# A change to a kernel

A Trainium2 kernel in raw Bass. Each change is traced through the code before it is run; then its result is given, and at the end why.

## The inputs

From the reference program:

~~~python
D_MODEL = 1024
BATCH = 1
SEQ = 256
DEPTH = 1
CHUNK = 64
D_CONV = 3 * D_MODEL // 4
CONV_WIDTH = 31
D_SSM = D_MODEL // 4
SSM_GROUP = 16
N_SSM_GROUPS = D_SSM // SSM_GROUP
SSM_STATE = 64
D_IN = 2 * D_CONV + D_SSM + 2 * D_MODEL
N_EXPERTS = 32
TOP_K = 4
D_FF_EXPERT = D_MODEL
SWIGLU_LIMIT = 7.0
SWIGLU_ALPHA = 1.702
MOE_BLOCK = 256
NORM_EPS = 1e-6
kernel_name = "hybrid_conformer_s5_moe_block"
_drawn_inputs = setup_inputs
def setup_inputs(seed: int = 0) -> dict:
    key = jax.random.key(seed)
    ks = jax.random.split(key, 32)
    f32 = jnp.float32
    L, D, G, P, H = DEPTH, D_MODEL, N_SSM_GROUPS, SSM_STATE, SSM_GROUP
    E, F = N_EXPERTS, D_FF_EXPERT
    def nrm(k, shape, scale):
        return jax.random.normal(k, shape, f32) * scale
    log_step = jax.random.uniform(ks[9], (L, G), f32, math.log(1e-3), math.log(1e-1))
    a_re = -0.5 + nrm(ks[7], (L, G, P), 0.01)
    a_im = math.pi * jnp.arange(P, dtype=f32)[None, None, :] + nrm(ks[8], (L, G, P), 0.01)
    return {
        "x": nrm(ks[0], (BATCH, SEQ, D), 1.0),
        "norm_mix_g": 1.0 + nrm(ks[1], (L, D), 0.05),
        "w_in": nrm(ks[2], (L, D, D_IN), D ** -0.5),
        "conv_w": nrm(ks[3], (L, CONV_WIDTH, D_CONV), CONV_WIDTH ** -0.5),
        "conv_b": nrm(ks[4], (L, D_CONV), 0.02),
        "conv_ln_g": 1.0 + nrm(ks[5], (L, D_CONV), 0.05),
        "conv_ln_b": nrm(ks[6], (L, D_CONV), 0.02),
        "w_conv_out": nrm(ks[10], (L, D_CONV, D), D_CONV ** -0.5),
        "ssm_a_re": a_re,
        "ssm_a_im": a_im,
        "ssm_log_step": log_step,
        "ssm_b_re": nrm(ks[11], (L, G, P, H), (2 * H) ** -0.5),
        "ssm_b_im": nrm(ks[12], (L, G, P, H), (2 * H) ** -0.5),
        "ssm_c_re": nrm(ks[13], (L, G, H, P), (2 * P) ** -0.5),
        "ssm_c_im": nrm(ks[14], (L, G, H, P), (2 * P) ** -0.5),
        "ssm_d": nrm(ks[15], (L, D_SSM), 1.0),
        "w_ssm_glu": nrm(ks[16], (L, D_SSM, D_SSM), D_SSM ** -0.5),
        "b_ssm_glu": nrm(ks[17], (L, D_SSM), 0.02),
        "w_ssm_out": nrm(ks[18], (L, D_SSM, D), D_SSM ** -0.5),
        "w_out": nrm(ks[19], (L, D, D), D ** -0.5),
        "norm_ffn_g": 1.0 + nrm(ks[20], (L, D), 0.05),
        "w_router": nrm(ks[21], (L, D, E), D ** -0.5),
        "b_router": nrm(ks[22], (L, E), 0.01),
        "w_gate_up": nrm(ks[23], (L, E, D, 2 * F), D ** -0.5),
        "b_gate_up": nrm(ks[24], (L, E, 2 * F), 0.02),
        "w_down": nrm(ks[25], (L, E, F, D), F ** -0.5),
        "b_down": nrm(ks[26], (L, E, D), 0.02),
        "norm_final_g": 1.0 + nrm(ks[27], (D,), 0.05),
    }
def setup_inputs(seed=0):
    import zlib
    import numpy as np
    out = dict(_drawn_inputs(seed))
    spreads = {}
    factors = {'conv_ln_b': 2.916,
     'ssm_a_re': 64.0,
     'b_ssm_glu': 7.726,
     'b_gate_up': 5.38,
     'b_down': 6.171,
     'ssm_a_im': 2.75,
     'ssm_b_re': 4.07,
     'ssm_b_im': 5.884,
     'ssm_c_re': 3.614,
     'ssm_c_im': 3.244}
    for name, (base, spread) in spreads.items():
        noise = np.random.default_rng([zlib.crc32(name.encode()), seed]).standard_normal(out[name].shape)
        drawn = base * np.exp(spread * noise) if base else spread * noise
        out[name] = __import__('jax').numpy.asarray(drawn.astype(out[name].dtype))
    for name, factor in factors.items():
        out[name] = (out[name] * factor).astype(out[name].dtype)
    return out
~~~

## The kernel

This version passes the check below. Parts that the changes do not touch are left out, as marked.

~~~python
# ... lines 1 to 3 stand in the diff
from contextlib import ExitStack
F32 = mybir.dt.float32
BF16 = mybir.dt.bfloat16
I32 = mybir.dt.int32
U32 = mybir.dt.uint32
ALU = mybir.AluOpType
ACT = mybir.ActivationFunctionType
AX = mybir.AxisListType
D = 1024
T = 256
TT = T // 128
KD = D // 128
DC = 768
KC = DC // 128
W = 31
DS = 256
G, P, H = 16, 64, 16
ST = G * P // 128
E = 32
TOPK = 4
FF = 1024
CAP = 64
MORE = T // CAP - 1
EPS = 1e-6
CH = 2048
SLOTS = 24
PER = 12
# ... lines 31 to 35 left out
C2 = float(np.float32(np.round((TWO_PI - C1) * 2 ** 20) / 2 ** 20))
# ... lines 37 to 43 stand in the diff
MORE_STEPS = MORE * BLOCK_STEPS + AGAIN_STEPS
def build(nc, x, norm_mix_g, w_in, conv_w, conv_b, conv_ln_g, conv_ln_b, w_conv_out,
# ... lines 46 to 48 left out
    with ExitStack() as ctx:
        def sb(name, shape, dt=F32):
            return ctx.enter_context(nc.sbuf_tensor(name, shape, dt))
        def sem(name):
            return ctx.enter_context(nc.semaphore(name))
        ring = sb("ring", [128, SLOTS * CH])
        def at(slot, n, off=0):
            return ring[:, slot * CH + off:slot * CH + off + n]
        def grid(ap, *dims):
            names = "abcd"[:len(dims)]
            sizes = {c: d for c, d in zip(names[1:], dims[1:])}
            return ap.rearrange(f"p ({' '.join(names)}) -> p {' '.join(names)}", **sizes)
# ... lines 61 to 76 left out
        PADT = T + W - 1
        vT = grid(at(21, KC * PADT), KC, PADT)
        silu = grid(at(21, KC * T), KC, T)
        conv = grid(at(22, KC * T), KC, T)
# ... lines 81 to 87 left out
        gffn = at(19, D)
        lg = grid(at(20, 64, 1280), TT, E)
        sel = grid(at(20, 256, 1344), TT * TOPK, E)
        mask = grid(at(20, 64, 1600), TT, E)
        v8 = grid(at(20, 16, 1664), TT, 8)
# ... lines 93 to 101 stand in the diff
        area = sb("area", [128, 3584])
        hT = grid(area[:, 0:2048], KD, T)
        uT = grid(area[:, 2048:2560], 2, T)
        q_pool = grid(area[:, 2560:3072], 2, T)
        ones_1, diag = area[:, 2560:2688], grid(area[:, 2688:2944], TT, 128)
        rstd_all = area[:, 3072:3328]
        sig_a = grid(area[:, 3072:3584], 2, T)
        mean, rstdc = area[:, 3072:3328], area[:, 3328:3584]
# ... lines 110 to 115 stand in the diff
        rank = sb("rank", [128, TT, E + 1])
# ... lines 117 to 123 stand in the diff
        nums = sb("nums", [1, 2 * E + 1], I32)
# ... lines 125 to 127 left out
        taps = grid(late[:, 54:54 + KC * W], KC, W)
# ... lines 129 to 142 left out
        bank = [ctx.enter_context(nc.psum_tensor(f"bank{i}", [128, 512], F32)) for i in range(8)]
        p_ls, p_g, p_cb, p_lg, p_lb = par[:, 0:8], par[:, 8:16], par[:, 16:22], par[:, 22:28], par[:, 28:34]
# ... lines 145 to 147 left out
        top_sum, neg_top = sm[:, 8:10], sm[:, 10:12]
# ... lines 149 to 160 left out
        wout_in = sem("wout_in")
# ... lines 162 to 168 stand in the diff
        consts = sem("consts")
# ... lines 170 to 218 left out
        x1_sq = sem("x1_sq")
        var_h = sem("var_h")
        std_h = sem("std_h")
        h_ready = sem("h_ready")
# ... lines 223 to 227 left out
        probs = sem("probs")
        mask_ready = sem("mask_ready")
        cum_pe = sem("cum_pe")
# ... lines 231 to 237 stand in the diff
        h_pe = sem("h_pe")
        h_row = sem("h_row")
        hT_pe = sem("hT_pe")
        h_T = sem("h_T")
        chunk_used = sem("chunk_used")
        g_clip = sem("g_clip")
        g_sig = sem("g_sig")
        act_ready = sem("act_ready")
        spT_pe = sem("spT_pe")
        spT_sb = sem("spT_sb")
        aT_pe = sem("aT_pe")
        a_T = sem("a_T")
        y_row = sem("y_row")
        spread_ready = sem("spread_ready")
        lin_ready = sem("lin_ready")
        swi = sem("swi")
        passed = sem("passed")
        step = sem("step")
# ... lines 256 to 258 left out
        std_f = sem("std_f")
# ... lines 260 to 267 stand in the diff
                sp.dma_start(x_sb[:, t, :], x[0, t * 128:t * 128 + 128, :]).then_inc(x_in[t], 16)
            sp.dma_start(log_steps, ssm_log_step[0].rearrange("(t g) -> t g", g=2)).then_inc(par_in, 16)
            r0 = ST
            for src, n in ((norm_mix_g, 8), (conv_b, 6), (conv_ln_g, 6), (conv_ln_b, 6), (ssm_d, 2), (b_ssm_glu, 2)):
                sp.dma_start(par_rows[r0:r0 + n, :], src[0].rearrange("(k p) -> k p", p=128)).then_inc(par_in, 16)
                r0 += n
            for src in (ssm_a_re, ssm_a_im):
                sp.dma_start(par_rows[r0:r0 + ST, :], src[0].rearrange("(t g) p -> t (g p)", g=2)).then_inc(par_in, 16)
# ... lines 276 to 283 left out
            for ri, src in enumerate((ssm_c_re, ssm_c_im)):
                sp.dma_start(cld[:, ri, :, :], src[0].rearrange("(c g) h p -> (g h) c p", c=2)).then_inc(c_in, 16)
            for ri, src in enumerate((ssm_b_re, ssm_b_im)):
                sp.dma_start(ssb[:, ri, :, :], src[0].rearrange("(t g) p h -> (g p) t h", g=2)).then_inc(ssm_in, 16)
# ... lines 288 to 295 left out
            sp.dma_start(wconv, w_conv_out[0].rearrange("(k p) n -> p k n", p=128)).then_inc(wconv_in, 16)
# ... lines 297 to 313 stand in the diff
            load(0, 10, 0)
            def load_over_win(js):
                for j in js:
                    sp.wait_ge(win_pe, NCH - WRING + (j - (NCH - WRING)) % WRING + 1)
                    load(0, j, 0)
            load_over_win((3, 4, 5, 0))
# ... lines 320 to 325 stand in the diff
            load(0, 11, 0)
            load(1, 0, 1)
# ... lines 328 to 331 left out
            for j in (1, 2, 3, 4):
                sp.wait_ge(wout_used, j)
                load(1, j, 1)
            load(1, 5, 1)
            sp.wait_ge(logits_pe, TT)
# ... lines 337 to 359 stand in the diff
                for h in range(2):
# ... lines 361 to 364 left out
        def _(pool):
            own = [0]
            def link(ins):
                own[0] += 1
                ins.then_inc(pool_own, 1)
                pool.wait_ge(pool_own, own[0])
# ... lines 371 to 376 left out
            g.tensor_copy(par_rows[0:ST, :].rearrange("t (g p) -> t g p", g=2),
                          log_steps.unsqueeze(2).to_broadcast([ST, 2, P])).then_inc(ls_rows, 1)
            g.memset(vT[:, :, 0:W - 1], 0.0).then_inc(consts, 1)
# ... lines 380 to 393 left out
            for ri in range(2):
                for ct in range(2):
                    ins = g.tensor_tensor(grid(at(23, 128, (2 * ct + ri) * 128), 2, P),
                                          cld[:, ri, ct, :].unsqueeze(1).to_broadcast([128, 2, P]),
                                          pmask[:, ri, :].unsqueeze(2).to_broadcast([128, 2, P]), ALU.mult)
            ins.then_inc(raw_ready, 1)
# ... lines 400 to 407 left out
            for ri in range(2):
                for ct in range(2):
                    ins = g.tensor_tensor(grid(at(11, 128, (2 * ct + ri) * 128), 4, 2, H),
                                          bbar[:, ri, 4 * ct:4 * ct + 4, :].unsqueeze(2).to_broadcast([128, 4, 2, H]),
                                          hmask.unsqueeze(1).unsqueeze(3).to_broadcast([128, 4, 2, H]), ALU.mult)
            ins.then_inc(raw_ready, 1)
# ... lines 414 to 439 left out
            for t in range(ST):
# ... lines 441 to 448 left out
                g.tensor_tensor(w_[:, 0, :], w_[:, 0, :], q_pool[:, 1, :], ALU.add)
                last = g.tensor_tensor(w_[:, 1, :], w_[:, 1, :], q_pool[:, 0, :], ALU.subtract)
                last.then_inc(turned, 1)
# ... lines 452 to 458 stand in the diff
            g.affine_select(out=tri, in_=tri, compare_op=ALU.is_gt, fill=0.0, base=0,
                            pattern=[[1, 128]], channel_multiplier=-1).then_inc(consts, 1)
        @block.scalar
        def _(act):
            s = nc.scalar
            for t in range(TT):
                act.wait_ge(x_in[t], 16)
                s.activation(squares[:, t, :], x_sb[:, t, :], ACT.Square, accum_out=ss[:, t:t + 1]).then_inc(x_sq, 1)
# ... lines 467 to 469 left out
            s.activation(par[:, :], bank[7][:, 0:54], ACT.Copy).then_inc(params_sb, 1)
            act.wait_ge(spread_pe, 1)
            s.activation(rstd_all, bank[6][:, 0:T], ACT.Copy).then_inc(rstd_sb, 1)
# ... lines 473 to 482 left out
            def take(n):
                c = ORDER[n]
                src = bank[4 + n % 4][:, :]
                act.wait_ge(win_pe, n + 1)
                if c in (3, 4, 5):
                    if c > 3:
                        act.wait_ge(win_dve, c - 3)
                    s.activation(sig_a, grid(src, 2, T), ACT.Sigmoid).then_inc(win_act, 1)
                elif c == 6:
                    s.activation(uT, grid(src, 2, T), ACT.Copy).then_inc(win_act, 1)
                elif c < 11:
                    s.activation(gateC[:, 2 * (c - 7):2 * (c - 7) + 2, :], grid(src, 2, T), ACT.Sigmoid).then_inc(win_act, 1)
                else:
                    s.activation(gateS[:, 2 * (c - 11):2 * (c - 11) + 2, :], grid(src, 2, T), ACT.Sigmoid).then_inc(win_act, 1)
            def bu_copy(t):
# ... lines 498 to 500 left out
                s.activation(bu[t % 2], grid(bank[t % 2][:, :], 2, T), ACT.Copy).then_inc(bu_sb, 1)
            take(0)
            act.wait_ge(rawT_pe, 1)
            s.activation(cT, grid(bank[0][:, :], 2, 2, 128), ACT.Copy).then_inc(rawT_sb, 1)
            take(2)
            act.wait_ge(rawT_pe, 2)
            s.activation(bT, grid(bank[1][:, :], 2, 2, 128), ACT.Copy).then_inc(rawT_sb, 1)
# ... lines 508 to 522 left out
            for k in range(KC):
                act.wait_ge(centred, k + 1)
                s.activation(silu[:, k, :], conv[:, k, :], ACT.Square).then_inc(conv_sq, 1)
# ... lines 526 to 535 left out
            for t in range(TT):
# ... lines 537 to 539 left out
                    act.wait_ge(wout_used, 4)
# ... lines 541 to 547 stand in the diff
                act.wait_ge(var_h, t + 1)
                s.activation(rstd[:, t:t + 1], ss[:, t:t + 1], ACT.Sqrt).then_inc(std_h, 1)
# ... lines 550 to 557 stand in the diff
                return s.activation(heT, grid(bank[7][:, :], 4, 128), ACT.Copy)
            def a_T_copy():
                return s.activation(actT, grid(bank[4][:, :], 4, 128), ACT.Copy)
            def y_row_copy():
                return s.activation(yrow, bank[6][:, :], ACT.Copy)
# ... lines 563 to 572 stand in the diff
            any_more = act.value_load(nums[0:1, 2 * E:2 * E + 1], min_val=0, max_val=E)
            with act.Fori(0, E // 2) as i:
                for half in range(2):
# ... lines 576 to 578 left out
                    act.wait_ge(h_pe, e + 2)
                    h_row_copy().then_inc(h_row, 1)
                    act.wait_ge(aT_pe, e + 1)
                    a_T_copy().then_inc(a_T, 1)
                    act.wait_ge(hT_pe, e + 2)
                    h_T_copy().then_inc(h_T, 1)
                    act.wait_ge(spT_pe, e + 1)
                    spread_copy().then_inc(spT_sb, 1)
                    act.wait_ge(chunk_used, e * PER + PER)
                    y_row_copy().then_inc(y_row, 1)
                    with act.If(any_more > 0):
                        over = act.value_load(nums[0:1, bass.ds(e, 1)], min_val=0, max_val=1)
                        with act.If(over > 0):
                            before = act.value_load(nums[0:1, bass.ds(e + E, 1)], min_val=0, max_val=E)
# ... lines 593 to 611 left out
                            act.sem_inc(passed, 1)
# ... lines 613 to 622 left out
        def _(dve):
            v = nc.vector
            own = [0]
            def link(ins):
                own[0] += 1
                ins.then_inc(dve_own, 1)
                dve.wait_ge(dve_own, own[0])
# ... lines 630 to 654 left out
            v.tensor_scalar(ra, ra, -1.0, TWO_PI / 4, ALU.mult, ALU.add).then_inc(dve_rr, 1)
# ... lines 656 to 680 left out
            v.tensor_tensor(bbar[:, 1, :, :], bbar[:, 1, :, :], btmp[:, :, :], ALU.add).then_inc(dve_f, 1)
# ... lines 682 to 688 left out
            last_tap = {}
# ... lines 690 to 701 stand in the diff
                        else:
                            own[0] += 1
                            last_tap[k] = own[0]
                            ins.then_inc(dve_own, 1)
# ... lines 706 to 713 left out
            for t in range(ST):
# ... lines 715 to 729 left out
                v.tensor_tensor(xs[t % NX][:, 1, :], xs[t % NX][:, 1, :], q_dve[:, 0, :], ALU.add).then_inc(states, 1)
# ... lines 731 to 741 left out
            for k in range(KC):
                v.tensor_tensor(conv[:, k, :], conv[:, k, :], mean, ALU.subtract).then_inc(centred, 1)
# ... lines 744 to 746 left out
            v.tensor_scalar(rstdc, bank[1][:, 0:T], 1.0 / DC, EPS, ALU.mult, ALU.add).then_inc(var_c, 1)
# ... lines 748 to 750 left out
            for k in range(KC):
                v.tensor_tensor(conv[:, k, :], conv[:, k, :], rstdc, ALU.mult).then_inc(scaled, 1)
# ... lines 753 to 763 left out
            for j in range(4):
# ... lines 765 to 767 left out
                v.tensor_tensor(gateC[:, 2 * j:2 * j + 2, :], gateC[:, 2 * j:2 * j + 2, :], gateS[:, 2 * j:2 * j + 2, :],
                                ALU.add).then_inc(mixed, 1)
# ... lines 770 to 772 left out
            def normed(t, dst, g, ready):
                link(v.reciprocal(rstd[:, t:t + 1], rstd[:, t:t + 1]))
                for h in range(2):
# ... lines 776 to 781 stand in the diff
            for t in range(TT):
                if t == 0:
# ... lines 784 to 794 stand in the diff
                v.tensor_copy(h2T[:, t, 4:8, :], grid(bank[5 + 2 * t][:, :], 4, 128)).then_inc(h2T_dve, 1)
# ... lines 796 to 802 left out
                link(v.tensor_copy(idxf[:, t, :], idx8[:, t, :]))
# ... lines 804 to 815 stand in the diff
            def picks(e, slot, buf):
# ... lines 817 to 827 left out
            def clip_lin():
                return v.tensor_scalar(lc, bank[5][:, :], 7.0, -7.0, ALU.min, ALU.max)
# ... lines 830 to 838 stand in the diff
            link(v.tensor_tensor(before_f, upto, over_f, ALU.subtract))
            v.tensor_copy(nums[:, 0:E], over_f).then_inc(step, 1)
# ... lines 841 to 847 stand in the diff
                    e = i * 2 + half
                    dve.wait_ge(h_pe, e + 1)
                    picks(e + 1, first, 1 - half).then_inc(pick_ready, 1)
                    dve.wait_ge(chunk_used, e * PER + KD)
                    clip_gate().then_inc(g_clip, 1)
                    clip_lin().then_inc(lin_ready, 1)
                    spreads(e, first).then_inc(spread_ready, 1)
# ... lines 855 to 858 left out
                    times_sigmoid().then_inc(act_ready, 1)
                    with dve.If(any_more > 0):
                        over = dve.value_load(nums[0:1, bass.ds(e, 1)], min_val=0, max_val=1)
                        with dve.If(over > 0):
                            before = dve.value_load(nums[0:1, bass.ds(e + E, 1)], min_val=0, max_val=E)
# ... lines 864 to 879 left out
                            picks(e + 1, first, 1 - half).then_inc(step, 1)
                            dve.wait_ge(step, a + 6)
                            dve.sem_inc(passed, 1)
# ... lines 883 to 889 left out
        def _(pe):
            mm, tr = nc.tensor.matmul, nc.tensor.transpose
# ... lines 892 to 1007 left out
            for j in range(4):
# ... lines 1009 to 1019 left out
                if j == 1:
                    pe.wait_ge(ssm_gated, 4)
# ... lines 1022 to 1029 stand in the diff
                        last.then_inc(h2T_pe, 1)
            def logits(t):
                pe.wait_ge(h2T_act, t + 1)
                pe.wait_ge(h2T_dve, t + 1)
# ... lines 1034 to 1042 stand in the diff
                for k in range(KD):
# ... lines 1044 to 1053 left out
                if t == 0:
# ... lines 1055 to 1062 stand in the diff
            mm(bank[5][:, E:2 * E], ones, mask[:, 0, :], start=True, stop=False)
# ... lines 1064 to 1075 stand in the diff
                    for h in range(2):
                        last = mm(bank[6][64 * h:64 * h + 64, :], pick[:, t, :], rows[:, t, h * 512:h * 512 + 512],
                                  start=(t == 0), stop=(t == TT - 1))
                return last
            def transposes(src, b):
                for m in range(4):
                    last = tr(bank[b][:, m * 128:m * 128 + 128], src[:, m * 128:m * 128 + 128], ident[:, :])
                return last
            def spread_transposes():
# ... lines 1085 to 1099 stand in the diff
                            last = mm(bank[4 + b][64 * h:64 * h + 64, :], heT[:, k % 4, k // 4 * 64:k // 4 * 64 + 64],
                                      w[:, b * FF + h * 512:b * FF + h * 512 + 512], start=False, stop=(k == KD - 1))
                    if uses is not None:
                        last.then_inc(chunk_used, 1)
# ... lines 1104 to 1111 stand in the diff
                                  w[:, k % 2, h * 512:h * 512 + 512], start=(k == 0), stop=(k == KD - 1))
# ... lines 1113 to 1188 stand in the diff
        "w_ssm_glu", "b_ssm_glu", "w_ssm_out", "w_out", "norm_ffn_g", "w_router", "b_router",
        "w_gate_up", "b_gate_up", "w_down", "b_down", "norm_final_g"]
# ... lines 1191 to 1200 left out
~~~

## The check

Each version is built for the chip and then run in the instruction-level simulator with its race detector on. The run must end, and the outputs must be finite and agree with the reference within bounds. A version can fail by a data race, a semaphore race, a deadlock, NaN or inf, wrong values, a read of memory that it has not written, or a refusal by the build. The simulator fills memory that was never written with NaN and refuses most reads of bytes that still belong to an earlier tile.

## Change 1, to the kernel above

~~~diff
--- before.py
+++ after.py
@@ -1,3 +1,4 @@
+import itertools
 import numpy as np
 import concourse.bass as bass
 from concourse import mybir
@@ -37,7 +38,8 @@
 C3 = float(TWO_PI - C1 - C2)
 ROUND = 12582912.0
 SCAN_TAPS = 4
-WARM = 2, 4
+PARTS = (1, 1, 1, 1, 1, 1, 1, 1, 1, 1, 2), (2, 2, 2, 2, 2, 2)
+WARM = 8, 2, 6, 3
 LEVELS = 8
 BLOCK_STEPS = 15
 AGAIN_STEPS = 6
@@ -93,9 +95,7 @@
         idx8 = grid(at(20, 16, 1680), TT, 8).bitcast(U32)
         idxf = grid(at(20, 16, 1696), TT, 8)
         pe4 = grid(at(20, 8, 1712), TT, TOPK)
-        gmT = ring[0:E, 20 * CH + 1728:20 * CH + 1728 + T]
         wrt = grid(at(19, KD * E, D), KD, E)
-        bdown = ring[0:E, 20 * CH:20 * CH + D]
         tri, ones = at(20, 128, 1024), at(20, 128, 1152)
         rows = sb("rows", [128, TT, D])
         x_sb = rows
@@ -110,6 +110,7 @@
         gc, sg, lc = area[:, 0:512], area[:, 512:1024], area[:, 1024:1536]
         actT = grid(area[:, 1536:2048], 4, 128)
         hrow, yrow = area[:, 2048:2560], area[:, 2560:3072]
+        bdown = area[0:E, 1536:2048], area[0:E, 2560:3072]
         heT = grid(area[:, 3072:3584], 4, 128)
         ident = sb("ident", [128, 128])
         iota = sb("iota", [128, T], BF16)
@@ -117,7 +118,8 @@
         gate = sb("gate", [128, TT, E + 1])
         pick = sb("pick", [128, TT, CAP])
         spread = sb("spread", [128, TT, 2, CAP])
-        spT = sb("spT", [128, 2, TT, 128])
+        spT = sb("spT", [128, TT, 128])
+        gmT = spT[0:E, :, :].rearrange("e t p -> e (t p)")
         biasb = sb("biasb", [96, 4 * 512], BF16)
         esel = sb("esel", [96, E + 1], BF16)
         onehot = sb("onehot", [96, 2, CAP], BF16)
@@ -162,7 +164,8 @@
         ffn_in = sem("ffn_in")
         down_in = sem("down_in")
         fin_in = sem("fin_in")
-        slot_in = [sem(f"slot_in{i}") for i in range(SLOTS)]
+        quad_in = [sem(f"quad_in{i}") for i in range(SLOTS // 4)]
+        end_in = [sem(f"end_in{i}") for i in range(4)]
         stored = sem("stored")
         dve_own = sem("dve_own")
         pool_own = sem("pool_own")
@@ -231,7 +234,6 @@
         gates_ready = sem("gates_ready")
         gmT_pe = sem("gmT_pe")
         gmT_sb = sem("gmT_sb")
-        bdown_pe = sem("bdown_pe")
         nums_ready = sem("nums_ready")
         biasb_ready = sem("biasb_ready")
         pick_ready = sem("pick_ready")
@@ -260,8 +262,8 @@
         o_ready = sem("o_ready")
         block = ctx.enter_context(nc.Block())
         win_v = w_in[0].rearrange("(k p) n -> p k n", p=128)
-        gu_v = w_gate_up[0].rearrange("e (k p) n -> e k p n", p=128)
-        dn_v = w_down[0].rearrange("e (c k p) n -> e c p k n", k=2, p=128)
+        gu_v = w_gate_up[0].rearrange("e (p k) n -> e p k n", p=128)
+        dn_v = w_down[0].rearrange("e (h p m) n -> e h p m n", p=128, m=4)
         @block.sync
         def _(sp):
             for t in range(TT):
@@ -297,17 +299,20 @@
             sp.wait_ge(tables, 1)
             sp.wait_ge(dve_f, 1)
             sp.dma_start(wssm, w_ssm_out[0].rearrange("(k p) n -> p k n", p=128)).then_inc(wssm_in, 16)
-            def load(e, j, half):
-                if j < KD:
-                    src, dst = gu_v[e, j], at(half * PER + j, CH)
+            def load(e, j, half, n=1, signal=None):
+                room = at(half * PER + j, n * CH)
+                c = j - KD
+                if c < 0:
+                    src, dst = gu_v[e, :, j:j + n, :], grid(room, n, CH)
+                elif n == 4:
+                    src, dst = dn_v[e].rearrange("h p m n -> p h m n"), grid(room, 2, 4, D)
                 else:
-                    src, dst = dn_v[e, j - KD], grid(at(half * PER + j, CH), 2, D)
-                sp.dma_start(dst, src).then_inc(slot_in[half * PER + j], 16)
+                    src, dst = dn_v[e, c // 2, :, c % 2 * 2:c % 2 * 2 + 2 * n, :], grid(room, 2 * n, D)
+                sp.dma_start(dst, src).then_inc(quad_in[(half * PER + j) // 4] if signal is None else signal, 16)
             sp.wait_ge(y_pe, ST)
             sp.dma_start(gffn, norm_ffn_g.to_broadcast([128, D])).then_inc(ffn_in, 16)
-            sp.dma_start(wrt, w_router[0].rearrange("(k p) n -> p k n", p=128)).then_inc(ffn_in, 16)
+            sp.dma_start(wrt, w_router[0].rearrange("(p k) n -> p k n", p=128)).then_inc(ffn_in, 16)
             sp.dma_start(brow, b_router.to_broadcast([128, E])).then_inc(ffn_in, 16)
-            sp.dma_start(bdown, b_down[0]).then_inc(down_in, 16)
             sp.wait_ge(states, ST)
             load(1, 11, 1)
             load(0, 9, 0)
@@ -320,6 +325,8 @@
             sp.wait_ge(biasb_ready, 1)
             sp.dma_start(wout, w_out[0].rearrange("(k p) n -> p k n", p=128)).then_inc(wout_in, 16)
             load_over_win((1, 2))
+            for h in range(2):
+                sp.dma_start(bdown[h], b_down[0, :, h * 512:h * 512 + 512]).then_inc(down_in, 16)
             sp.wait_ge(silu_ready, KC)
             load(1, 10, 1)
             sp.wait_ge(ssm_pe, 4)
@@ -337,23 +344,29 @@
             load(1, 6, 1)
             sp.wait_ge(top8, TT)
             load(1, 7, 1)
-            sp.wait_ge(bdown_pe, 1)
-            sp.wait_ge(pick_ready, 1)
+            sp.wait_ge(gates_ready, TT)
             load(1, 8, 1)
             sp.wait_ge(nums_ready, 1)
             any_more = sp.value_load(nums[0:1, 2 * E:2 * E + 1], min_val=0, max_val=E)
-            with sp.Fori(0, E // 2 - 1) as i:
+            def refill(e, half, parts, signals=None):
+                with sp.If(any_more > 0):
+                    over = sp.value_load(nums[0:1, bass.ds(e, 1)], min_val=0, max_val=1)
+                    with sp.If(over > 0):
+                        before = sp.value_load(nums[0:1, bass.ds(e + E, 1)], min_val=0, max_val=E)
+                        sp.wait_ge(step, before * MORE_STEPS + MORE_STEPS + 1)
+                        sp.sem_inc(passed, 1)
+                j = 0
+                for n in parts:
+                    sp.wait_ge(chunk_used, e * PER + j + n)
+                    load(e + 2, j, half, n, None if signals is None or j < KD else signals[j - KD])
+                    j += n
+            refill(0, 0, PARTS[0])
+            refill(1, 1, PARTS[1])
+            with sp.Fori(1, E // 2 - 2) as i:
                 for half in range(2):
-                    e = i * 2 + half
-                    with sp.If(any_more > 0):
-                        over = sp.value_load(nums[0:1, bass.ds(e, 1)], min_val=0, max_val=1)
-                        with sp.If(over > 0):
-                            before = sp.value_load(nums[0:1, bass.ds(e + E, 1)], min_val=0, max_val=E)
-                            sp.wait_ge(step, before * MORE_STEPS + MORE_STEPS + 1)
-                            sp.sem_inc(passed, 1)
-                    for j in range(PER):
-                        sp.wait_ge(chunk_used, e * PER + j + 1)
-                        load(e + 2, j, half)
+                    refill(i * 2 + half, half, (4, 4, 4))
+            refill(E - 4, 0, (4, 4, 4))
+            refill(E - 3, 1, (4, 4, 1, 1, 1, 1), end_in)
             sp.wait_ge(chunk_used, E * PER - PER)
             sp.dma_start(at(0, D), norm_final_g.unsqueeze(0).to_broadcast([128, D])).then_inc(fin_in, 16)
             for t in range(TT):
@@ -452,7 +465,6 @@
                 pool.wait_ge(turned, t + 1)
             g.memset(rank[:, :, E:E + 1], -1.0).then_inc(consts, 1)
             g.memset(gate[:, :, E:E + 1], 0.0).then_inc(consts, 1)
-            g.memset(spT[:, :, :, :], 0.0).then_inc(spT_sb, 1)
             pool.wait_ge(y_pe, ST)
             g.memset(ones, 1.0).then_inc(consts, 1)
             link(g.memset(tri, 1.0))
@@ -541,7 +553,7 @@
                 for h in (1, 0):
                     if h == 0:
                         act.wait_ge(h_ready, 2 * t + 1)
-                    s.activation(area[:, 512 * h + 1024 * t:512 * h + 1024 * t + 512], bank[2 * t + h][:, :], ACT.Square,
+                    s.activation(area[:, 512 * h:512 * h + 512], bank[2 * t + h][:, :], ACT.Square,
                                  accum_out=ss4[:, 2 * t + h:2 * t + h + 1]).then_inc(x1_sq, 1)
                 act.wait_ge(h2T_pe, 2 * t + 1)
                 s.activation(h2T[:, t, 0:4, :], grid(bank[4 + 2 * t][:, :], 4, 128), ACT.Copy).then_inc(h2T_act, 1)
@@ -550,8 +562,6 @@
                 act.wait_ge(top8, t + 1)
                 s.activation(pe4[:, t, :], v8[:, t, 0:TOPK], ACT.Exp, bias=neg_top[:, t:t + 1],
                              accum_out=top_sum[:, t:t + 1]).then_inc(probs, 1)
-            act.wait_ge(gmT_pe, 1)
-            s.activation(gmT, bank[7][0:E, 0:T], ACT.Copy).then_inc(gmT_sb, 1)
             def h_row_copy():
                 return s.activation(hrow, bank[6][:, :], ACT.Copy)
             def h_T_copy():
@@ -563,10 +573,11 @@
             def sigmoid():
                 return s.activation(sg, gc, ACT.Sigmoid, scale=1.702)
             def spread_copy():
-                s.activation(spT[0:64, 0, :, :], grid(bank[5][0:64, 0:T], 2, 128), ACT.Copy)
-                return s.activation(spT[64:128, 1, :, :], grid(bank[5][64:128, 0:T], 2, 128), ACT.Copy)
+                return s.activation(spT[:, :, :], grid(bank[5][:, 0:T], 2, 128), ACT.Copy)
             act.wait_ge(h_pe, 1)
             h_row_copy().then_inc(h_row, 1)
+            act.wait_ge(gmT_pe, 1)
+            s.activation(gmT, bank[4][0:E, 0:T], ACT.Copy).then_inc(gmT_sb, 1)
             act.wait_ge(hT_pe, 1)
             h_T_copy().then_inc(h_T, 1)
             act.wait_ge(nums_ready, 1)
@@ -690,12 +701,12 @@
             def taps_of(j, ws):
                 for w in ws:
                     for k in (2 * j, 2 * j + 1):
-                        src = vT[:, k, w:w + T]
+                        src, acc = vT[:, k, w:w + T], bank[2][:, k % 2 * T:k % 2 * T + T]
                         if w == 0:
-                            ins = v.tensor_scalar(conv[:, k, :], src, taps[:, k, 0:1], p_cb[:, k:k + 1], ALU.mult, ALU.add)
+                            ins = v.tensor_scalar(acc, src, taps[:, k, 0:1], p_cb[:, k:k + 1], ALU.mult, ALU.add)
                         else:
                             dve.wait_ge(dve_own, last_tap[k])
-                            ins = v.scalar_tensor_tensor(conv[:, k, :], src, taps[:, k, w:w + 1], conv[:, k, :],
+                            ins = v.scalar_tensor_tensor(conv[:, k, :] if w == W - 1 else acc, src, taps[:, k, w:w + 1], acc,
                                                          ALU.mult, ALU.add)
                         if w == W - 1:
                             ins.then_inc(conv_done, 1)
@@ -776,6 +787,21 @@
                     c = slice(h * 512, h * 512 + 512)
                     last = v.scalar_tensor_tensor(dst[:, c], bank[2 * t + h][:, :], rstd[:, t:t + 1], g[:, c], ALU.mult, ALU.mult)
                     last.then_inc(ready, 1)
+            def weighed_by_k(t):
+                dst = rows[:, t, :].rearrange("a (k p) -> a p k", p=128)
+                for h in range(2):
+                    if h == 1:
+                        dve.wait_ge(x1_sq, 2 * t + 1)
+                    p, c = slice(h * 64, h * 64 + 64), slice(h * 512, h * 512 + 512)
+                    v.tensor_tensor(dst[:, p, :], grid(gffn[:, c], 64, KD), grid(bank[2 * t + h][:, :], 64, KD),
+                                    ALU.mult).then_inc(h_ready, 1)
+            def gates(t):
+                dve.wait_ge(probs, t + 1)
+                link(v.reciprocal(top_sum[:, t:t + 1], top_sum[:, t:t + 1]))
+                link(v.tensor_scalar(pe4[:, t, :], pe4[:, t, :], top_sum[:, t:t + 1], None, ALU.mult))
+                dve.wait_ge(mask_ready, t + 1)
+                link(v.tensor_tensor(selv[:, t], selv[:, t], pe4[:, t, :].unsqueeze(2).to_broadcast([128, TOPK, E]), ALU.mult))
+                v.tensor_reduce(gate[:, t, 0:E], selv[:, t].rearrange("p k e -> p e k"), AX.X, ALU.add).then_inc(gates_ready, 1)
             dve.wait_ge(ffn_in, 48)
             dve.wait_ge(consts, 4)
             selv = sel.rearrange("p (t k) e -> p t k e", t=TT)
@@ -784,11 +810,7 @@
                     dve.wait_ge(x1_pe, 1)
                 else:
                     dve.wait_ge(wout_used, 4)
-                for h in range(2):
-                    if h == 1:
-                        dve.wait_ge(x1_sq, 2 * t + 1)
-                    c = slice(h * 512, h * 512 + 512)
-                    v.tensor_tensor(rows[:, t, c], gffn[:, c], bank[2 * t + h][:, :], ALU.mult).then_inc(h_ready, 1)
+                weighed_by_k(t)
                 dve.wait_ge(x1_sq, 2 * t + 2)
                 row_var(t).then_inc(var_h, 1)
                 dve.wait_ge(h2T_pe, 2 * t + 2)
@@ -804,12 +826,9 @@
                 link(v.tensor_tensor(selv[:, t], iota[:, 0:E].unsqueeze(1).to_broadcast([128, TOPK, E]),
                                      idxf[:, t, 0:TOPK].unsqueeze(2).to_broadcast([128, TOPK, E]), ALU.is_equal))
                 v.tensor_reduce(mask[:, t, :], selv[:, t].rearrange("p k e -> p e k"), AX.X, ALU.add).then_inc(mask_ready, 1)
-                dve.wait_ge(probs, t + 1)
-                link(v.reciprocal(top_sum[:, t:t + 1], top_sum[:, t:t + 1]))
-                link(v.tensor_scalar(pe4[:, t, :], pe4[:, t, :], top_sum[:, t:t + 1], None, ALU.mult))
-                dve.wait_ge(mask_ready, t + 1)
-                link(v.tensor_tensor(selv[:, t], selv[:, t], pe4[:, t, :].unsqueeze(2).to_broadcast([128, TOPK, E]), ALU.mult))
-                v.tensor_reduce(gate[:, t, 0:E], selv[:, t].rearrange("p k e -> p e k"), AX.X, ALU.add).then_inc(gates_ready, 1)
+                if t == 0:
+                    gates(0)
+            dve.wait_ge(mask_ready, TT)
             dve.wait_ge(cum_pe, 1)
             link(v.scalar_tensor_tensor(rank[:, :, 0:E], grid(bank[5][:, 0:TT * E], TT, E), 1.0, mask, ALU.add, ALU.mult))
             link(v.tensor_scalar(rank[:, :, 0:E], rank[:, :, 0:E], -1.0, None, ALU.add))
@@ -830,9 +849,10 @@
             def lin_times_gate():
                 return v.scalar_tensor_tensor(lc, lc, 1.0, gc, ALU.add, ALU.mult)
             def times_sigmoid():
-                return v.tensor_tensor(lc, lc, sg, ALU.mult)
+                return v.tensor_tensor(gc.rearrange("a (m p) -> a p m", p=128), grid(lc, 128, 4), grid(sg, 128, 4), ALU.mult)
             first = iota[:, 0:CAP]
             picks(0, first, 0).then_inc(pick_ready, 1)
+            gates(1)
             over_f, upto, before_f = numf[:, 0:E], numf[:, E + 1:2 * E + 1], numf[:, 2 * E + 1:3 * E + 1]
             link(v.tensor_scalar(over_f, bank[5][0:1, 2 * E:3 * E], float(CAP), None, ALU.is_gt))
             link(v.tensor_tensor_scan(upto, over_f, over_f, 0.0, ALU.add, ALU.bypass))
@@ -841,7 +861,7 @@
             v.tensor_copy(nums[:, E:2 * E], before_f)
             v.tensor_copy(nums[:, 2 * E:2 * E + 1], upto[:, E - 1:E]).then_inc(nums_ready, 1)
             dve.wait_ge(nums_ready, 1)
-            v.memset(yrow, 0.0).then_inc(y_row, 1)
+            dve.wait_ge(gates_ready, TT)
             any_more = dve.value_load(nums[0:1, 2 * E:2 * E + 1], min_val=0, max_val=E)
             with dve.Fori(0, E // 2) as i:
                 for half in range(2):
@@ -1022,8 +1042,8 @@
                     for n in range(4):
                         mm(bank[n][:, :], ident[:, :], x_sb[:, n // 2, n % 2 * 512:n % 2 * 512 + 512], start=True, stop=False)
             def h2_transposes(t):
+                pe.wait_ge(h_ready, 2 * t + 2)
                 for k in range(KD):
-                    pe.wait_ge(h_ready, 2 * t + k // 4 + 1)
                     last = tr(bank[4 + 2 * t + k // 4][:, k % 4 * 128:k % 4 * 128 + 128],
                               rows[:, t, k * 128:k * 128 + 128], ident[:, :])
                     if k % 4 == 3:
@@ -1034,9 +1054,9 @@
                 for k in range(KD):
                     last = mm(bank[4 + 2 * t][:, 0:E], h2T[:, t, k, :], wrt[:, k, :], start=(k == 0), stop=(k == KD - 1))
                 last.then_inc(logits_pe, 1)
-            def stay_warm(n):
+            def stay_warm(n, b=5):
                 for _ in range(n):
-                    mm(bank[5][:, 0:128], ident[:, :], ident[:, :], start=True, stop=True)
+                    mm(bank[b][:, 0:128], ident[:, :], ident[:, :], start=True, stop=True)
             pe.wait_ge(wout_in, 16)
             pe.wait_ge(ffn_in, 48)
             for t in range(TT):
@@ -1055,8 +1075,9 @@
                     last.then_inc(x1_pe, 1)
             stay_warm(WARM[0])
             h2_transposes(1)
+            stay_warm(WARM[1])
             logits(1)
-            stay_warm(WARM[1])
+            stay_warm(WARM[2])
             pe.wait_ge(consts, 8)
             pe.wait_ge(mask_ready, TT)
             mm(bank[5][:, 0:E], tri, mask[:, 0, :], start=True, stop=True)
@@ -1064,12 +1085,9 @@
             mm(bank[5][:, E:2 * E], tri, mask[:, 1, :], start=False, stop=True)
             mm(bank[5][0:1, 2 * E:3 * E], ones[:, 0:1], mask[:, 0, :], start=True, stop=False)
             mm(bank[5][0:1, 2 * E:3 * E], ones[:, 0:1], mask[:, 1, :], start=False, stop=True).then_inc(cum_pe, 1)
-            pe.wait_ge(gates_ready, TT)
-            for t in range(TT):
-                last = tr(bank[7][0:E, t * 128:t * 128 + 128], gate[:, t, 0:E], ident[:, :])
-            last.then_inc(gmT_pe, 1)
+            stay_warm(WARM[3], 4)
             def down_bias(n):
-                return mm(bank[n][:, :], gmT[:, n // 2 * 128:n // 2 * 128 + 128], bdown[:, n % 2 * 512:n % 2 * 512 + 512],
+                return mm(bank[n][:, :], gmT[:, n // 2 * 128:n // 2 * 128 + 128], bdown[n % 2],
                           start=False, stop=False, skip_group_check=True)
             def gather():
                 for t in range(TT):
@@ -1085,15 +1103,14 @@
                 for t in range(TT):
                     last = tr(bank[5][:, t * 128:t * 128 + 128], spread[:, t, :, :].rearrange("p a b -> p (a b)"), ident[:, :])
                 return last
-            def gate_up(half, buf, part=None, uses=None):
-                ks = range(KD) if part is None else range(4 * part, 4 * part + 4)
-                for b in range(2 if 0 in ks else 0):
+            def gate_up(half, buf, uses=None):
+                for b in range(2):
                     for h in range(2):
                         mm(bank[4 + b][64 * h:64 * h + 64, :], onehot[:, buf, :], biasb[:, (2 * b + h) * 512:(2 * b + h + 1) * 512],
                            start=True, stop=False)
-                for k in ks:
-                    if uses is not None:
-                        pe.wait_ge(slot_in[half * PER + k], uses)
+                for k in range(KD):
+                    if uses is not None and k % 4 == 0:
+                        pe.wait_ge(quad_in[half * 3 + k // 4], uses[k // 4])
                     w = at(half * PER + k, CH)
                     for b in range(2):
                         for h in range(2):
@@ -1104,8 +1121,10 @@
                 return last
             def down(half, uses=None):
                 for k in range(KD):
-                    if uses is not None and k % 2 == 0:
-                        pe.wait_ge(slot_in[half * PER + KD + k // 2], uses)
+                    if uses is not None and uses[2] is None and k % 2 == 0:
+                        pe.wait_ge(end_in[k // 2], 16)
+                    elif uses is not None and k == 0:
+                        pe.wait_ge(quad_in[half * 3 + 2], uses[2])
                     w = grid(at(half * PER + KD + k // 2, CH), 2, D)
                     for h in range(2):
                         last = mm(bank[6][64 * h:64 * h + 64, :], actT[:, k % 4, k // 4 * 64:k // 4 * 64 + 64],
@@ -1113,76 +1132,116 @@
                     if uses is not None and k % 2:
                         last.then_inc(chunk_used, 1)
                 return last
+            def scatter_half(n, stop=False):
+                r = slice(n % 2 * 64, n % 2 * 64 + 64)
+                return mm(bank[n][:, :], spT[r, n // 2, :], yrow[r, :], start=False, stop=stop, skip_group_check=True)
             def scatter():
                 for n in range(4):
-                    last = mm(bank[n][:, :], spT[:, n % 2, n // 2, :], yrow, start=False, stop=False, skip_group_check=True)
+                    last = scatter_half(n)
                 return last
+            def gates_up(e, half, uses):
+                pe.wait_ge(h_T, e + 1)
+                gate_up(half, half, uses)
+            def fetch_next(e):
+                pe.wait_ge(pick_ready, e + 2)
+                gather().then_inc(h_pe, 1)
+            def downs(e, half, uses):
+                pe.wait_ge(act_ready, e + 1)
+                transposes(gc, 4).then_inc(aT_pe, 1)
+                pe.wait_ge(h_row, e + 2)
+                transposes(hrow, 7).then_inc(hT_pe, 1)
+                pe.wait_ge(spread_ready, e + 1)
+                spread_transposes().then_inc(spT_pe, 1)
+                pe.wait_ge(a_T, e + 1)
+                down(half, uses)
+            def add_last(e):
+                pe.wait_ge(y_row, e)
+                pe.wait_ge(spT_sb, e)
+                scatter()
+            def more_blocks(e, half):
+                with pe.If(any_more > 0):
+                    over = pe.value_load(nums[0:1, bass.ds(e, 1)], min_val=0, max_val=1)
+                    with pe.If(over > 0):
+                        before = pe.value_load(nums[0:1, bass.ds(e + E, 1)], min_val=0, max_val=E)
+                        pe.wait_ge(y_row, e + 1)
+                        pe.sem_inc(passed, 1)
+                        with pe.Fori(0, MORE) as b:
+                            o = before * MORE_STEPS + b * BLOCK_STEPS + 1
+                            pe.wait_ge(step, o)
+                            scatter().then_inc(step, 1)
+                            pe.wait_ge(step, o + 2)
+                            gather().then_inc(step, 1)
+                            pe.wait_ge(step, o + 4)
+                            transposes(hrow, 7)
+                            spread_transposes().then_inc(step, 1)
+                            pe.wait_ge(step, o + 6)
+                            gate_up(half, half).then_inc(step, 1)
+                            pe.wait_ge(step, o + 11)
+                            transposes(gc, 4).then_inc(step, 1)
+                            pe.wait_ge(step, o + 13)
+                            down(half).then_inc(step, 1)
+                        a = before * MORE_STEPS + MORE * BLOCK_STEPS + 1
+                        pe.wait_ge(step, a)
+                        scatter().then_inc(step, 1)
+                        pe.wait_ge(step, a + 2)
+                        gather().then_inc(step, 1)
+                        pe.wait_ge(step, a + 4)
+                        transposes(hrow, 7).then_inc(step, 1)
+                        pe.wait_ge(step, a + 6)
+                        pe.sem_inc(passed, 1)
+            def loads_of(half, g):
+                ends = list(itertools.accumulate(PARTS[half]))
+                return sum(1 for n in ends if 4 * g < n <= 4 * g + 4)
+            first_loads = 64, 64, 64
+            later = [first_loads[g] + 16 * loads_of(half, g) - 16 for half in range(2) for g in range(3)]
+            later = later[0:3], later[3:6]
             pe.wait_ge(pick_ready, 1)
             gather().then_inc(h_pe, 1)
+            pe.wait_ge(gates_ready, TT)
+            for t in range(TT):
+                last = tr(bank[4][0:E, t * 128:t * 128 + 128], gate[:, t, 0:E], ident[:, :])
+            last.then_inc(gmT_pe, 1)
+            pe.wait_ge(h_row, 1)
+            transposes(hrow, 7).then_inc(hT_pe, 1)
             pe.wait_ge(gmT_sb, 1)
-            pe.wait_ge(down_in, 16)
-            down_bias(0)
-            pe.wait_ge(h_row, 1)
             pe.wait_ge(nums_ready, 1)
-            transposes(hrow, 7).then_inc(hT_pe, 1)
-            for n in range(1, 4):
-                last = down_bias(n)
-            last.then_inc(bdown_pe, 1)
+            gates_up(0, 0, first_loads)
             any_more = pe.value_load(nums[0:1, 2 * E:2 * E + 1], min_val=0, max_val=E)
-            with pe.Fori(0, E // 2) as i:
+            pe.wait_ge(down_in, 32)
+            for n in range(4):
+                down_bias(n)
+            fetch_next(0)
+            downs(0, 0, first_loads)
+            more_blocks(0, 0)
+            gates_up(1, 1, first_loads)
+            add_last(1)
+            fetch_next(1)
+            downs(1, 1, first_loads)
+            more_blocks(1, 1)
+            with pe.Fori(1, E // 2 - 1) as i:
                 for half in range(2):
                     e = i * 2 + half
-                    pe.wait_ge(h_T, e + 1)
-                    pe.wait_ge(spT_sb, e + 1)
-                    gate_up(half, half, 0, i * 16 + 16)
-                    pe.wait_ge(pick_ready, e + 2)
-                    pe.wait_ge(y_row, e + 1)
-                    gather().then_inc(h_pe, 1)
-                    gate_up(half, half, 1, i * 16 + 16)
-                    scatter()
-                    pe.wait_ge(act_ready, e + 1)
-                    transposes(lc, 4).then_inc(aT_pe, 1)
-                    pe.wait_ge(h_row, e + 2)
-                    transposes(hrow, 7).then_inc(hT_pe, 1)
-                    pe.wait_ge(spread_ready, e + 1)
-                    spread_transposes().then_inc(spT_pe, 1)
-                    pe.wait_ge(a_T, e + 1)
-                    down(half, i * 16 + 16)
-                    with pe.If(any_more > 0):
-                        over = pe.value_load(nums[0:1, bass.ds(e, 1)], min_val=0, max_val=1)
-                        with pe.If(over > 0):
-                            before = pe.value_load(nums[0:1, bass.ds(e + E, 1)], min_val=0, max_val=E)
-                            pe.wait_ge(y_row, e + 2)
-                            pe.sem_inc(passed, 1)
-                            with pe.Fori(0, MORE) as b:
-                                o = before * MORE_STEPS + b * BLOCK_STEPS + 1
-                                pe.wait_ge(step, o)
-                                scatter().then_inc(step, 1)
-                                pe.wait_ge(step, o + 2)
-                                gather().then_inc(step, 1)
-                                pe.wait_ge(step, o + 4)
-                                transposes(hrow, 7)
-                                spread_transposes().then_inc(step, 1)
-                                pe.wait_ge(step, o + 6)
-                                gate_up(half, half).then_inc(step, 1)
-                                pe.wait_ge(step, o + 11)
-                                transposes(lc, 4).then_inc(step, 1)
-                                pe.wait_ge(step, o + 13)
-                                down(half).then_inc(step, 1)
-                            a = before * MORE_STEPS + MORE * BLOCK_STEPS + 1
-                            pe.wait_ge(step, a)
-                            scatter().then_inc(step, 1)
-                            pe.wait_ge(step, a + 2)
-                            gather().then_inc(step, 1)
-                            pe.wait_ge(step, a + 4)
-                            transposes(hrow, 7).then_inc(step, 1)
-                            pe.wait_ge(step, a + 6)
-                            pe.sem_inc(passed, 1)
-            pe.wait_ge(y_row, E + 1)
-            pe.wait_ge(spT_sb, E + 1)
+                    uses = [i * 16 + n for n in later[half]]
+                    gates_up(e, half, uses)
+                    add_last(e)
+                    fetch_next(e)
+                    downs(e, half, uses)
+                    more_blocks(e, half)
+            for half in range(2):
+                e = E - 2 + half
+                uses = [(E // 2 - 1) * 16 + n for n in later[half]]
+                if half == 1:
+                    uses[2] = None
+                gates_up(e, half, uses)
+                add_last(e)
+                fetch_next(e)
+                downs(e, half, uses)
+                more_blocks(e, half)
+            pe.wait_ge(y_row, E)
+            pe.wait_ge(spT_sb, E)
             for t in range(TT):
                 for h in range(2):
-                    last = mm(bank[2 * t + h][:, :], spT[:, h, t, :], yrow, start=False, stop=True, skip_group_check=True)
+                    last = scatter_half(2 * t + h, stop=True)
                 last.then_inc(x2_pe, 1)
 _INS = ["x", "norm_mix_g", "w_in", "conv_w", "conv_b", "conv_ln_g", "conv_ln_b", "w_conv_out",
         "ssm_a_re", "ssm_a_im", "ssm_log_step", "ssm_b_re", "ssm_b_im", "ssm_c_re", "ssm_c_im", "ssm_d",
~~~

### Trace

1. Hunks in order.
- `PARTS`, four `WARM` values, `itertools`.
- `bdown` moves from slot 20 to `area[0:E, 1536:2048]` and `area[0:E, 2560:3072]`. `spT` becomes [128, TT, 128], and `gmT` is a view of its partitions 0-31.
- `slot_in` becomes six `quad_in` and four `end_in`. `bdown_pe` goes.
- `gu_v`, `dn_v` and the router load are re-indexed. `load` takes n slots.
- SP refill is peeled. Its wait before `load(1, 8, 1)` becomes `gates_ready`.
- The Pool memset of `spT` and the DVE memset of `yrow` go, each with one count of `spT_sb` or `y_row`.
- ACT square scratch is 0:1024. The gmT copy reads bank 4. `spread_copy` is one instruction over bank 5.
- Conv taps accumulate in bank 2.
- DVE: `weighed_by_k`, `gates`, and `times_sigmoid` into `gc`.
- PE: warm matmuls in bank 4, half-height scatters, and a reordered expert loop.

2. Do the refills and waits of `quad_in` agree? Initially each quad gets four single loads, 64, equal to `first_loads`; some of those calls are in unseen lines.
- `PARTS[0]` ends at 1..10 and 12, so quads get 4, 4, 3 loads. `PARTS[1]` gives 2, 2, 2.
- At i=1 the wait is 16 + 64 + 16·loads − 16 = 128, 128, 112 for half 0, and 96 each for half 1. That is every load of experts 2 and 3.
- Each later trip adds one 4-slot load per quad, 16, matching `i * 16`.
- SP's loop i=1..13 loads experts 4..29; `refill(28)` and `refill(29)` load 30 and 31. Expert 31's down slots use `end_in`, 16 each, read by `pe.wait_ge(end_in[k // 2], 16)`.
- A refill of a quad starts only after a `chunk_used` that follows PE's full wait on it, so no early completion fills a count. This closes.

3. Do the shapes of `load` hold? n=2 at j=10: c=2, `dn_v[e, 1, :, 0:4, :]` into `grid(room, 4, D)`, 4096 elements. n=4 at j=8 fills 2·4·1024 = 8192. Both fit.

4. Do the permutations agree?
- `weighed_by_k` puts feature p·8+k at position k·128+p. Router and gate_up weights use "(p k)", so `h2T[:, t, k, :]` and `heT` meet row p·8+k.
- `times_sigmoid` puts column p·4+m at m·128+p. `down` step k uses m=k%4, h=k//4, and slot KD+k//2 holds `c // 2` = h and m = c%2·2+k%2. This agrees.
- Both halves of rows are needed by every transpose, and `pe.wait_ge(h_ready, 2 * t + 2)` now waits for both.

5. Who writes `bdown`'s bytes before its reads? The DMA follows `load_over_win((1, 2))`; the printed order 3, 4, 5, 0, 1, 2 fits six ring chunks, and the last then waits for the last `win_pe`, so hT's 1536:2048 is dead. q_pool (2560:3072) is dead if `states` ST follows `turned`, whose wait is unseen. ACT squares now stay in 0:1024. For t=1 they rewrite t=0's scratch after `act.wait_ge(var_h, t + 1)`. `actT` and `yrow` are first written after `aT_pe` and `chunk_used`, both behind `down_bias` on PE. This closes as far as printed.

6. Is `gmT` safe inside `spT`? The ACT write precedes `gmT_sb`; PE reads it in `down_bias`; the first `spread_copy` needs `spT_pe` 1, a later PE increment. The gate transposes in bank 4 come after `mask_ready` TT and `gates_ready`, and gate_up overwrites bank 4 after `gmT_sb`. Closed.

7. Slot 20: `load(1, 8, 1)` now waits for `gates_ready` TT. The last readers of pe4 and mask precede gates(1)'s reduce on DVE, which is itself the last reader of sel, and PE's reads of tri, ones and mask precede `cum_pe`, which DVE waited for. `numf` is declared in unseen lines.

8. The conv accumulator: each instruction has at most one PSUM tensor input and writes fp32, which is legal. Whether PE uses bank 2 meanwhile stands in unseen lines 892 to 1007. This stays open.

9. Half-height scatters: `spT[r, n // 2, :]` and `yrow[r, :]` start at the same partition, 0 or 64, and consecutive row tiles go to different banks. The Trainium skill's PSUM page warns about different row tiles in one bank; bank n always gets the same half, and PE's wait for `a_T`, which follows `aT_pe`, stands between `down_bias` and the first of these scatters. The yrow zeros are no longer needed, because `add_last` starts at expert 1 with `y_row` ≥ 1.

10. Now the removed waits. The old loop had, before gate_up, `pe.wait_ge(h_T, e + 1)` and `pe.wait_ge(spT_sb, e + 1)`. With the memset's count, the second meant that the spread copy of expert e−1 was finished. That copy reads `bank[5][:, 0:T]`, and gate_up's b=1 writes `bank[4 + b]` = bank 5. Does any other wait take over?

The new `gates_up` has only `pe.wait_ge(h_T, e + 1)`. The equivalent wait, `pe.wait_ge(spT_sb, e)`, sits in `add_last`, which runs after `gates_up`.

11. Trace e=1. PE in `downs(0, ...)`: `aT_pe` 1, wait `h_row` 2, hrow transposes with `hT_pe` 2, spread transposes into bank 5 with `spT_pe` 1, wait `a_T` 1, down. ACT in trip 0: h_row, a_T, `h_T_copy().then_inc(h_T, 1)` (h_T = 2), then `act.wait_ge(spT_pe, e + 1)` and `spread_copy()`, then y_row.

PE next runs `gates_up(1, 1, first_loads)`: h_T ≥ 2 is met by the copy that ACT issues before `spread_copy`. Then bias matmuls with `start=True` write bank 4 and bank 5. The first `quad_in` wait comes after them and concerns loads only.

12. Could another chain order the copy? `a_T` and `h_T` both precede it on ACT. `chunk_used` and `quad_in` come from PE and SP, and SP waits on nothing that follows the copy. `act_ready` is from DVE before it. `more_blocks` waits only under `over > 0`. The only increments after the copy are `spT_sb` and `y_row`, and PE waits for them in `add_last(1)`, after the whole gate_up. So the ACT read of bank 5 and the PE write of bank 5 are unordered. The same holds at e=2 through 31 whenever the extra blocks are skipped. PE's sixteen down matmuls usually give ACT time, but that is timing and no order. The PSUM page says the hardware does not arbitrate such an overlap and raises a collision error.

13. Neighbours: bank 4 is protected by `a_T`, bank 7 by `h_T`, bank 6 by `y_row` before `fetch_next`. Only bank 5 lost its guard. At e=0 `nums_ready` covers bank 5.

14. Weighing: the load counts, permutations and aliases hold as printed; bank 2 in the conv is open. The missing wait between `spread_copy` and the next gate_up on bank 5 is unordered on every schedule, so the race detector should report it first. The forecast is a data race on PSUM bank 5.

Verdict before the run: it fails with a data race (chance of passing: 14 in 100).

### Result

The version failed with a data race.

~~~text
PsumBankConflict: PSUM bank conflict (core 0): PE WRITE(bank5) and the earlier Activation READ(bank5) both use PSUM bank 5, partitions 0-31, and nothing orders them: the earlier instruction is Activation instruction #66 and engine PE is only synchronized with Activation instructions through #65.
Prior Instruction I-908 : ACT Activation wait:S[spT_pe]>=R[Activation_tmp_895] out=[dt.float32@spT_set:[[256, 128], [1, 256]]] in=[dt.float32@bank5_set:[[512, 128], [1, 256]], 0, 1, 0] func=ActivationFunctionType.Copy  update:S[spT_sb]++1
Current Instruction I-2970 :  PE Matmult out=[dt.float32@bank5_set:[[512, 64], [1, 512]]] in=[dt.bfloat16@biasb_set+1024:[[2048, 96], [1, 512]], dt.bfloat16@onehot_set+64:[[128, 96], [1, 64]]] start_tensor_calc=True stop_tensor_calc=False tile_size=(128, 64) tile_position=(0, 0) 
~~~

## Trying a fix

Steps 10 to 12 found this fault. I-908 is `spread_copy` reading `bank5` and raising `spT_sb`; I-2970 is the `onehot`/`biasb` matmul of `gate_up(1, 1, ...)`. PE knows Activation only through #65, while the copy is #66. A repair can wait for `spT_sb` e + 1 before the next `gate_up`.

~~~diff
--- before.py
+++ after.py
@@ -1155,4 +1155,5 @@
                 pe.wait_ge(a_T, e + 1)
                 down(half, uses)
+                pe.wait_ge(spT_sb, e + 1)
             def add_last(e):
                 pe.wait_ge(y_row, e)
~~~

The wait at the end of `downs` puts every later `gate_up`, peeled or looped, behind the spread copy of expert e. The copy needs only `spT_pe` e + 1, which PE raises earlier in `downs`, so no cycle arises. Counts match, because the memset's increment is gone and each expert adds one. A hidden second fault remains possible, in the half-height scatters or the extra blocks, but their printed orders hold, so passing is likely. Chance of passing: 77 in 100.

The patched version passed the check.

The run confirms that the added wait clears the conflict; the patched version was not run on a chip. It cures the fault by real order and gives up any overlap of the copy with the next expert's bank 4 bias matmuls. The head of `gates_up`, for e ≥ 1, would serve too. "The copy needs only `spT_pe` e + 1" is too narrow: ACT first passes `h_pe`, `aT_pe` and `hT_pe`, also raised earlier. Lines 576 to 578 of ACT's trip are left out, so that no wait there closes a cycle rests on the run and not on the printed code. The message prints no expert number.

## Why change 1 failed

The deciding rule, from the message and the Trainium skill's PSUM page, is that two engines on one bank and quadrant must be ordered. Before the change PE waited for `spT_sb` ahead of `gate_up`, and the memset's extra count made that wait cover the previous expert's copy. A chip is exposed too: the page says the hardware does not arbitrate, raises `PSUM_COLLISION`, and colliding readers mostly get wrong data. Whether the two overlap in time there was not run.

The trace in hindsight. The forecast before the first run was right. Steps 10 to 12 decided it, and they hold.

Step 5 (an unseen `turned` wait), step 7 (`numf`) and step 8 (bank 2 during the conv, left open) rested on left-out lines, as did step 2's initial loads. The patched version keeps those parts and passes the same check, so in the simulator these doubts are settled. Step 9's point on row tiles in different banks is likewise kept there; the chip was not run.

To carry over. When a wait is moved later, list every buffer and PSUM bank that the waiting engine touches between its old and new place. For each one that the wait guarded, check that some remaining chain of waits starts from an increment on the other engine's last conflicting access, or on a later compute instruction or drain of that engine. For a PSUM bank, a read against a read counts too. An increment from an earlier instruction does not cover that access.
